# A change to a kernel

A Trainium2 kernel in Tile. Each change is traced through the code before it is run; then its result is given, and at the end why.

## The inputs

From the reference program:

~~~python
D_MODEL = 1024
BATCH = 1
SEQ = 512
DEPTH = 1
GLA_HEADS = 4
GLA_DK = D_MODEL // 8
GLA_DV = D_MODEL // 4
GLA_RANK = 16
GLA_TAU = 16.0
GLA_CHUNK = 64
SWA_HEADS = 16
SWA_KV_HEADS = 2
SWA_HEAD_DIM = 64
SWA_WINDOW = 128
ROPE_DIM = SWA_HEAD_DIM // 4
ROPE_THETA = 500000.0
D_FF = -((-8 * D_MODEL) // (3 * 256)) * 256
GLA_QK = GLA_HEADS * GLA_DK
GLA_V = GLA_HEADS * GLA_DV
SWA_Q = SWA_HEADS * SWA_HEAD_DIM
SWA_KV = SWA_KV_HEADS * SWA_HEAD_DIM
SPLIT_SIZES = (GLA_QK, GLA_QK, GLA_V, GLA_V, GLA_RANK, SWA_Q, SWA_KV, SWA_KV, D_MODEL, D_MODEL)
D_IN = sum(SPLIT_SIZES)
SPLIT_POINTS = tuple(int(s) for s in np.cumsum(SPLIT_SIZES)[:-1])
DEEPNORM_ALPHA = (2.0 * DEPTH) ** 0.25
DEEPNORM_BETA = (8.0 * DEPTH) ** -0.25
LN_EPS = 1e-5
RMS_EPS = 1e-6
kernel_name = 'hybrid_gla_swa_sink_gated_deepnorm'
_drawn_inputs = setup_inputs
def setup_inputs(seed: int = 0) -> dict:
    key = jax.random.key(seed)
    ks = jax.random.split(key, 18)
    f32 = jnp.float32
    L = DEPTH
    def nrm(k, shape, fan_in, scale=1.0):
        return jax.random.normal(k, shape, f32) * (scale * fan_in ** -0.5)
    def gain(k, shape):
        return 1.0 + 0.02 * jax.random.normal(k, shape, f32)
    def bias(k, shape, s=0.02):
        return s * jax.random.normal(k, shape, f32)
    x = jax.random.normal(ks[0], (BATCH, SEQ, D_MODEL), f32)
    offset = jax.random.randint(ks[1], (BATCH, 1), 0, 1024, dtype=jnp.int32)
    positions = offset + jnp.arange(SEQ, dtype=jnp.int32)[None, :]
    return {
        'x': x,
        'positions': positions,
        'w_in': nrm(ks[2], (L, D_MODEL, D_IN), D_MODEL),
        'w_decay_up': nrm(ks[3], (L, GLA_RANK, GLA_QK), GLA_RANK),
        'b_decay': bias(ks[4], (L, GLA_QK), 0.1),
        'gla_norm_g': gain(ks[5], (L, GLA_DV)),
        'w_branch_a': nrm(ks[6], (L, GLA_V, D_MODEL), GLA_V),
        'w_branch_b': nrm(ks[7], (L, SWA_Q, D_MODEL), SWA_Q),
        'sinks': 0.5 * jax.random.normal(ks[8], (L, SWA_HEADS), f32),
        'w_out': nrm(ks[9], (L, D_MODEL, D_MODEL), D_MODEL, DEEPNORM_BETA),
        'ln1_g': gain(ks[10], (L, D_MODEL)),
        'ln1_b': bias(ks[11], (L, D_MODEL)),
        'w_ffn_gate': nrm(ks[12], (L, D_MODEL, D_FF), D_MODEL),
        'w_ffn_up': nrm(ks[13], (L, D_MODEL, D_FF), D_MODEL),
        'w_ffn_down': nrm(ks[14], (L, D_FF, D_MODEL), D_FF, DEEPNORM_BETA),
        'ln2_g': gain(ks[15], (L, D_MODEL)),
        'ln2_b': bias(ks[16], (L, D_MODEL)),
    }
def setup_inputs(seed=0):
    import zlib
    import numpy as np
    out = dict(_drawn_inputs(seed))
    spreads = {}
    factors = {'w_decay_up': 3.239,
     'b_decay': 7.814,
     'gla_norm_g': 22.529,
     'sinks': 200.0,
     'ln1_g': 2.799,
     'ln1_b': 2.708,
     'ln2_g': 23.417,
     'ln2_b': 23.384,
     'w_branch_b': 3.981}
    for name, (base, spread) in spreads.items():
        noise = np.random.default_rng([zlib.crc32(name.encode()), seed]).standard_normal(out[name].shape)
        drawn = base * np.exp(spread * noise) if base else spread * noise
        out[name] = __import__('jax').numpy.asarray(drawn.astype(out[name].dtype))
    for name, factor in factors.items():
        out[name] = (out[name] * factor).astype(out[name].dtype)
    return out
~~~

## The kernel

This version passes the check below.

~~~python
import math
from contextlib import ExitStack
import concourse.bass as bass
import concourse.tile as tile
from concourse import mybir
from concourse.masks import make_identity
from concourse._compat import with_exitstack
F32 = mybir.dt.float32
F32R = mybir.dt.float32r
I32 = mybir.dt.int32
AF = mybir.ActivationFunctionType
ALU = mybir.AluOpType
AX = mybir.AxisListType
P = 128
T = 512
D = 1024
NK = D // P
NT = T // P
FF = 2816
NF = FF // P
RANK = 16
DK = 128
DV = 256
HD = 64
ALPHA = 2.0 ** 0.25
LN_EPS = 1e-5
RMS_EPS = 1e-6
TAU = 16.0
NEG = -3.0e38
C_QA, C_KA, C_VA, C_RA, C_DL = 0, 512, 1024, 2048, 3072
C_QB, C_KB, C_GA, C_GB = 3088, 4112, 4368, 5392
@with_exitstack
def tile_decoder_layer(
    ctx: ExitStack,
    tc: tile.TileContext,
    x: bass.AP,
    positions: bass.AP,
    w_in: bass.AP,
    w_decay_up: bass.AP,
    b_decay: bass.AP,
    gla_norm_g: bass.AP,
    w_branch_a: bass.AP,
    w_branch_b: bass.AP,
    sinks: bass.AP,
    w_out: bass.AP,
    ln1_g: bass.AP,
    ln1_b: bass.AP,
    w_ffn_gate: bass.AP,
    w_ffn_up: bass.AP,
    w_ffn_down: bass.AP,
    ln2_g: bass.AP,
    ln2_b: bass.AP,
    rope: bass.AP,
    out: bass.AP,
):
    nc = tc.nc
    PE, ACT, DVE, POOL = nc.tensor, nc.scalar, nc.vector, nc.gpsimd
    const = ctx.enter_context(tc.tile_pool(name="const", bufs=1))
    pool = ctx.enter_context(tc.tile_pool(name="pool", bufs=1))
    small = ctx.enter_context(tc.tile_pool(name="small", bufs=6))
    psum = ctx.enter_context(tc.tile_pool(name="psum", bufs=4, space=bass.MemoryType.PSUM))
    def big(name):
        return pool.tile([P, NK, T], F32R, tag="big", name=name, bufs=2)
    def hold(name, dt=F32):
        return pool.tile([P, 512], dt, tag="hold", name=name, bufs=44)
    def scratch(name, dt=F32):
        return pool.tile([P, 512], dt, tag="scratch", name=name, bufs=12)
    def stat(name, n):
        return small.tile([P, n], F32, tag=f"st{n}", name=name)
    def ps_mm(name):
        return psum.tile([P, 512], F32, tag="mm", name=name)
    def ps_at(name):
        return psum.tile([P, 512], F32, tag="at", name=name)
    xv, ov = x[0], out[0]
    wi = w_in[0]
    def cols(w, c0, n=256):
        v = w.rearrange("(k p) c -> p k c", p=P)
        return [v[:, k : k + 1024 // n, c0 : c0 + n] for k in range(0, NK, 1024 // n)]
    def rows(w, k0, nk, c0):
        v = w.rearrange("(k p) c -> p k c", p=P)
        return [v[:, k : k + 2, c0 : c0 + 512] for k in range(k0, k0 + nk, 2)]
    units = []
    index = {}
    def plan(key, srcs):
        index[key] = (len(units), len(srcs), srcs[0].shape[2])
        for s in srcs:
            units.append((key, s))
    plan("kv", cols(wi, C_KB))
    for j in range(4):
        plan(("qb", j), cols(wi, C_QB + 256 * j))
    for j in range(2):
        plan(("va", j), rows(wi, 0, NK, C_VA + 512 * j))
    for j in range(2):
        plan(("ka", j), cols(wi, C_KA + 256 * j))
    for j in range(2):
        plan(("qa", j), cols(wi, C_QA + 256 * j))
    for j in range(4):
        plan(("r", j), cols(wi, C_RA + 256 * j))
    for j in range(4):
        plan(("gb", j), cols(wi, C_GB + 256 * j))
    for j in range(4):
        plan(("bb", j), cols(w_branch_b[0], 256 * j))
    for j in range(4):
        plan(("ga", j), cols(wi, C_GA + 256 * j))
    for j in range(4):
        plan(("ba", j), cols(w_branch_a[0], 256 * j))
    for j in range(2):
        plan(("wo", j), rows(w_out[0], 0, NK, 512 * j))
    for j in range(NF // 2):
        plan(("fg", j), cols(w_ffn_gate[0], 256 * j))
        plan(("fu", j), cols(w_ffn_up[0], 256 * j))
    for j in range(2):
        plan(("dn", j), rows(w_ffn_down[0], 0, NF, 512 * j))
    AHEAD = 3
    NRAW = 3
    raws, ready = [], []
    def fetch_to(n):
        while len(raws) < min(n, len(units)):
            i = len(raws)
            src = units[i][1]
            raw = pool.tile([P, 1024], F32, tag="raw", name=f"raw{i}", bufs=NRAW)
            nc.sync.dma_start(raw.rearrange("p (a b) -> p a b", b=src.shape[2]), src)
            raws.append(raw)
    def prep_to(n):
        while len(ready) < min(n, len(units)):
            i = len(ready)
            fetch_to(i + 1)
            raw = raws[i]
            wh = pool.tile([P, 1024], F32R, tag="wh", name=f"wh{i}", bufs=5)
            wl = pool.tile([P, 1024], F32R, tag="wl", name=f"wl{i}", bufs=5)
            ACT.copy(wh, raw)
            DVE.tensor_tensor(wl, raw, wh.bitcast(F32), ALU.subtract)
            ready.append((wh, wl))
            fetch_to(i + NRAW)
    def weight(key, k, c0, n):
        first, cnt, width = index[key]
        per = 1024 // width
        i = first + k // per
        prep_to(i + 1 + AHEAD)
        wh, wl = ready[i]
        s = slice((k % per) * width + c0, (k % per) * width + c0 + n)
        return wh[:, s], wl[:, s]
    ident = const.tile([P, P], F32, tag="ident", name="ident")
    make_identity(nc, ident)
    wd = [hold(f"wd{i}", F32R) for i in range(2)]
    for i in range(2):
        POOL.memset(wd[i].bitcast(F32), 0.0)
    mask = const.tile([P, 2, P], F32, tag="mask", name="mask")
    POOL.memset(mask, 0.0)
    POOL.affine_select(out=mask[:, 0, :], in_=mask[:, 0, :], compare_op=ALU.is_gt, fill=NEG,
                       base=0, pattern=[[1, P]], channel_multiplier=-1)
    POOL.affine_select(out=mask[:, 1, :], in_=mask[:, 1, :], compare_op=ALU.is_ge, fill=NEG,
                       base=0, pattern=[[-1, P]], channel_multiplier=1)
    ones = hold("ones")
    POOL.memset(ones, 1.0)
    POOL.memset(ones.rearrange("p (c t) -> p c t", t=P)[:, :, 0:1], 0.0)
    bdec = const.tile([P, 4], F32, tag="bdec", name="bdec")
    gng = const.tile([P, 2], F32, tag="gng", name="gng")
    sink = const.tile([P, 16], F32, tag="sink", name="sink")
    ropec = const.tile([P, 2], F32, tag="ropec", name="ropec")
    xh, xl = big("xh"), big("xl")
    def split_evac(src, dh, dl):
        ACT.copy(dh, src)
        DVE.tensor_tensor(dl, src, dh.bitcast(F32), ALU.subtract)
    def transpose_in(src, t, dh, dl, tag):
        ts = slice(t * P, (t + 1) * P)
        for kg in range(2):
            pt = ps_at(f"pt_{tag}{t}_{kg}")
            for kk in range(4):
                PE.transpose(pt[:, kk * P : (kk + 1) * P], src[kg][:, kk * P : (kk + 1) * P], ident)
            ks_ = slice(4 * kg, 4 * kg + 4)
            split_evac(pt.rearrange("p (k t) -> p k t", t=P), dh[:, ks_, ts], dl[:, ks_, ts])
    def load_x(t):
        xr = [scratch(f"x{t}_{i}") for i in range(2)]
        for i in range(2):
            nc.sync.dma_start(xr[i], xv[t * P : (t + 1) * P, i * 512 : (i + 1) * 512])
        return xr
    def feat_tile(ps, key, m, dh, dl, n0=0, n1=T):
        i = 0
        for k in range(NK):
            h, l = weight(key, k, m * P, P)
            for w, d in ((h, dh), (h, dl), (l, dh)):
                PE.matmul(ps[:, n0:n1], w, d[k][:, n0:n1] if isinstance(d, list) else d[:, k, n0:n1],
                          start=i == 0, stop=i == 3 * NK - 1)
                i += 1
    nc.scalar.preload_act_table(AF.Sin)
    xr = [load_x(0), load_x(1)]
    fetch_to(2)
    wraw = scratch("wlow").rearrange("p (k c) -> p k c", k=16)
    nc.sync.dma_start(wraw[:, 0:NK, 0:16], wi[:, C_DL : C_DL + RANK].rearrange("(k p) c -> p k c", p=P))
    xr += [load_x(2), load_x(3)]
    fetch_to(3)
    nc.sync.dma_start(ropec, rope)
    posi = scratch("posi", I32)
    nc.sync.dma_start(posi, positions.broadcast_to([P, T]))
    ur = scratch("upraw")
    for i in range(6):
        nc.sync.dma_start(ur[16 * i : 16 * i + 16], w_decay_up[0])
    nc.sync.dma_start(bdec, b_decay[0].rearrange("(h p) -> p h", p=P))
    nc.sync.dma_start(sink, sinks.broadcast_to([P, 16]))
    nc.sync.dma_start(gng, gla_norm_g[0].rearrange("(h p) -> p h", p=P))
    pk, pv, pd = ps_mm("pk"), ps_mm("pv"), ps_mm("pd")
    for half in range(2):
        transpose_in(xr[2 * half], 2 * half, xh, xl, "x")
        transpose_in(xr[2 * half + 1], 2 * half + 1, xh, xl, "x")
        n0, n1 = 256 * half, 256 * half + 256
        if half == 0:
            prep_to(2)
        feat_tile(pk, "kv", 0, xh, xl, n0, n1)
        if half == 0:
            for i in range(2):
                w = wd[i].rearrange("p (k c) -> p k c", k=4)
                wr = wraw[:, 4 * i : 4 * i + 4, 0:16]
                ACT.copy(w[:, :, 0:16], wr)
                DVE.tensor_tensor(w[:, :, 16:32], wr, w[:, :, 0:16].bitcast(F32), ALU.subtract)
        feat_tile(pv, "kv", 1, xh, xl, n0, n1)
        for k in range(NK):
            w = wd[k // 4][:, (k % 4) * P : (k % 4 + 1) * P]
            PE.matmul(pd[:, n0:n1], w, xh[:, k, n0:n1], start=k == 0, stop=False)
            PE.matmul(pd[:, n0:n1], w, xl[:, k, n0:n1], start=False, stop=k == NK - 1)
    rcos, rsin = hold("rcos"), hold("rsin")
    ang, turns = scratch("ang"), scratch("turns")
    magic = 1.5 * 2.0 ** 23
    c1, c2 = 6.25, 0.03125
    c3 = math.floor((2 * math.pi - c1 - c2) * 2 ** 17) / 2 ** 17
    c4 = 2 * math.pi - c1 - c2 - c3
    PI = 3.1415925
    DVE.tensor_copy(ang, posi)
    DVE.tensor_scalar(ang, ang, ropec[:, 0:1], None, ALU.mult)
    DVE.tensor_scalar(turns, ang, 1.0 / (2 * math.pi), magic, ALU.mult, ALU.add)
    DVE.tensor_scalar(turns, turns, -magic, None, ALU.add)
    for c in (c1, c2, c3, c4):
        DVE.scalar_tensor_tensor(ang, turns, -c, ang, ALU.mult, ALU.add)
    DVE.tensor_scalar(rsin, ang, PI, -PI, ALU.min, ALU.max)
    ACT.activation(rsin, rsin, AF.Sin)
    DVE.tensor_scalar(rsin, rsin, ropec[:, 1:2], None, ALU.mult)
    DVE.tensor_scalar(turns, ang, math.pi / 2, -2 * math.pi, ALU.is_gt, ALU.mult)
    DVE.scalar_tensor_tensor(rcos, ang, math.pi / 2, turns, ALU.add, ALU.add)
    DVE.tensor_scalar(rcos, rcos, PI, -PI, ALU.min, ALU.max)
    ACT.activation(rcos, rcos, AF.Sin)
    swap = [*range(8, 16), *range(0, 8), *range(16, 32)]
    def rotate(ps, name, scale):
        qs = scratch(f"{name}s")
        ACT.mul(qs, ps, scale)
        sh = scratch(f"{name}h")
        DVE.stream_shuffle(sh, qs, swap)
        POOL.tensor_tensor(qs, qs, rcos, ALU.mult)
        POOL.tensor_tensor(sh, sh, rsin, ALU.mult)
        DVE.tensor_tensor(qs, qs, sh, ALU.add)
        return qs
    LO, HI = slice(0, HD), slice(HD, P)
    kph = [hold(f"kph{i}", F32R) for i in range(2)]
    kpl = [hold(f"kpl{i}", F32R) for i in range(2)]
    vtok = hold("vtok")
    kr = rotate(pk, "kr", 1.0)
    for kv, own, oth in ((0, LO, HI), (1, HI, LO)):
        ACT.copy(kph[kv][own], kr[own])
        ACT.copy(kph[kv][oth], kr[own])
        DVE.tensor_tensor(kpl[kv][own], kr[own], kph[kv][own].bitcast(F32), ALU.subtract)
        DVE.tensor_tensor(kpl[kv][oth], kr[own], kph[kv][own].bitcast(F32), ALU.subtract)
    vf = scratch("vf")
    ACT.copy(vf, pv)
    def transpose_v():
        pvt = ps_at("pvt")
        for b in range(NT):
            PE.transpose(pvt[:, b * P : (b + 1) * P], vf[:, b * P : (b + 1) * P], ident)
        ACT.copy(vtok, pvt)
    qp = []
    def swa_query(j, m):
        pq = ps_mm(f"pq{j}_{m}")
        feat_tile(pq, ("qb", j), m, xh, xl)
        qr = rotate(pq, f"qr{j}_{m}", 0.125)
        for own, oth in ((LO, HI), (HI, LO)):
            t = hold(f"qp{len(qp)}", F32R)
            ACT.copy(t[own], qr[own])
            DVE.tensor_tensor(t[oth], qr[own], t[own].bitcast(F32), ALU.subtract)
            qp.append(t)
    obh, obl = [], []
    def swa_scores(g, b):
        kv = g // 2
        nb = 1 if b == 0 else 2
        nk = nb * P
        k0 = (b + 1 - nb) * P
        if b == 0:
            for a in range(2):
                obh.append(hold(f"obh{2 * g + a}", F32R))
                obl.append(hold(f"obl{2 * g + a}", F32R))
        mk = mask.rearrange("p a k -> p (a k)")[:, (2 - nb) * P :]
        hp = 4 // nb
        mx = stat(f"mx{g}_{b}", 4)
        sk = sink[:, 4 * g : 4 * g + 4]
        S = []
        for h0 in range(0, 4, hp):
            pt = ps_at(f"sc{g}_{b}_{h0}").rearrange("p (h k) -> p h k", h=hp)
            st = scratch(f"S{g}_{b}_{h0}").rearrange("p (h k) -> p h k", h=hp)
            for h in range(hp):
                q = qp[4 * g + h0 + h][:, b * P : (b + 1) * P]
                PE.matmul(pt[:, h, :], q, kph[kv][:, k0 : k0 + nk], start=True, stop=False)
                PE.matmul(pt[:, h, :], q, kpl[kv][:, k0 : k0 + nk], start=False, stop=True)
            for h in range(hp):
                S.append(st[:, h, :])
                DVE.tensor_tensor_reduce(st[:, h, :], pt[:, h, :], mk, 1.0, sk[:, h0 + h : h0 + h + 1],
                                         ALU.add, ALU.max, mx[:, h0 + h : h0 + h + 1])
        nm = stat(f"nm{g}_{b}", 4)
        DVE.tensor_scalar(nm, mx, -1.0, None, ALU.mult)
        es = stat(f"es{g}_{b}", 4)
        DVE.tensor_tensor(es, sk, mx, ALU.subtract)
        den = stat(f"den{g}_{b}", 4)
        for h in range(4):
            ACT.activation(S[h], S[h], AF.Exp, bias=nm[:, h : h + 1], accum_out=den[:, h : h + 1])
        ACT.activation(es, es, AF.Exp)
        DVE.tensor_tensor(den, den, es, ALU.add)
        DVE.reciprocal(den, den)
        for h in range(4):
            DVE.tensor_scalar(S[h], S[h], den[:, h : h + 1], None, ALU.mult)
        return S, nb
    def swa_values(g, b, S, nb):
        kv = g // 2
        PT = []
        for n in range(nb):
            pt = ps_at(f"pp{g}_{b}_{n}")
            for h in range(4):
                PE.transpose(pt[:, h * P : (h + 1) * P], S[h][:, n * P : (n + 1) * P], ident)
            d = scratch(f"PT{g}_{b}_{n}")
            if n == 0:
                ACT.copy(d, pt)
            else:
                DVE.tensor_copy(d, pt)
            PT.append(d.rearrange("p (h q) -> p h q", h=4))
        po = ps_at(f"po{g}_{b}").rearrange("p (a q) -> p a q", q=P)
        for n in range(nb):
            for par in range(2):
                blk = b + 1 - nb + n
                PE.matmul(po[par * HD : (par + 1) * HD, 0:2, :],
                          vtok[:, blk * P + kv * HD : blk * P + (kv + 1) * HD],
                          PT[n][:, par::2, :], start=n == 0, stop=n == nb - 1)
        bs = slice(b * P, (b + 1) * P)
        for a in range(2):
            split_evac(po[:, a, :], obh[2 * g + a][:, bs], obl[2 * g + a][:, bs])
    va = [[None] * 2 for c in range(NT)]
    def gla_values(j):
        for c in range(NT):
            va[c][j] = hold(f"va{c}_{j}")
        pa = [ps_mm(f"pva{j}_{c}") for c in range(NT)]
        for k in range(NK):
            h, l = weight(("va", j), k, 0, 512)
            for c in range(NT):
                cs = slice(c * P, (c + 1) * P)
                for i, (d, w) in enumerate(((xh, h), (xl, h), (xh, l))):
                    PE.matmul(pa[c], d[:, k, cs], w, start=k == 0 and i == 0, stop=k == NK - 1 and i == 2)
            if k == NK - 1:
                for c in range(NT):
                    ACT.copy(va[c][j], pa[c])
            if k % 2:
                yield
    def low_rank():
        ds_ = hold("dstack", F32R)
        ACT.copy(ds_[0:32], pd[0:32])
        ACT.copy(ds_[64:96], pd[0:32])
        DVE.tensor_tensor(ds_[32:64], pd[0:32], ds_[0:32].bitcast(F32), ALU.subtract)
        us = hold("upstack", F32R)
        ACT.copy(us[0:96], ur[0:96])
        DVE.tensor_tensor(us[64:96], ur[64:96], us[64:96].bitcast(F32), ALU.subtract)
        return ds_, us
    ks, qs, fdec, kt = [None] * 4, [None] * 4, [None] * 4, [None] * 4
    def decay(h, ds_, us):
        pz = ps_at(f"pz{h}")
        PE.matmul(pz, us[0:96, h * P : (h + 1) * P], ds_[0:96], start=True, stop=True)
        bd = bdec[:, h : h + 1]
        e, zm = scratch(f"e{h}"), scratch(f"zm{h}")
        ACT.activation(e, pz, AF.Abs, bias=bd)
        DVE.tensor_scalar(zm, pz, bd, 0.0, ALU.add, ALU.min)
        ACT.activation(e, e, AF.Exp, scale=-1.0)
        ACT.activation(e, e, AF.Ln, bias=1.0)
        POOL.tensor_tensor(zm, zm, e, ALU.subtract)
        DVE.tensor_tensor_scan(e, ones, zm, 0.0, ALU.mult, ALU.add)
        ev = e.rearrange("p (c t) -> p c t", t=P)
        mid, last = ev[:, :, 63:64], ev[:, :, 127:128]
        f = stat(f"f{h}", 4)
        DVE.tensor_tensor(f.unsqueeze(2), last, mid, ALU.subtract)
        DVE.tensor_tensor(f[:, 0:3].unsqueeze(2), f[:, 0:3].unsqueeze(2), mid[:, 1:4], ALU.add)
        fd = const.tile([P, 4], F32, tag=f"fd{h}", name=f"fd{h}")
        ACT.activation(fd, f, AF.Exp, scale=1.0 / TAU)
        fdec[h] = fd
        POOL.tensor_tensor(zm.rearrange("p (c t) -> p c t", t=P), ev, mid.broadcast_to([P, 4, P]), ALU.subtract)
        ks[h], qs[h] = hold(f"ks{h}"), hold(f"qs{h}")
        ACT.activation(ks[h], zm, AF.Exp, scale=-1.0 / TAU)
        ACT.activation(qs[h], zm, AF.Exp, scale=1.0 / TAU)
    def gla_key(h):
        ps = ps_mm(f"pka{h}")
        feat_tile(ps, ("ka", h // 2), h % 2, xh, xl)
        DVE.tensor_tensor(ks[h], ps, ks[h], ALU.mult)
    def gla_key_turn(h):
        pt = ps_at(f"pkt{h}")
        for c in range(NT):
            PE.transpose(pt[:, c * P : (c + 1) * P], ks[h][:, c * P : (c + 1) * P], ident)
        kt[h] = hold(f"kt{h}")
        ACT.copy(kt[h], pt)
    def gla_query(h):
        ps = ps_mm(f"pqa{h}")
        feat_tile(ps, ("qa", h // 2), h % 2, xh, xl)
        DVE.scalar_tensor_tensor(qs[h], ps, DK ** -0.5, qs[h], ALU.mult, ALU.mult)
    oah, oal = [None] * NK, [None] * NK
    rs = [None] * NK
    sc, orow = [None] * 4, [None] * 4
    ss = const.tile([P, 4, NT], F32, tag="ss", name="ss")
    def silu_r(i):
        ps = ps_mm(f"pr{i}")
        feat_tile(ps, ("r", i // 2), i % 2, xh, xl)
        rs[i] = hold(f"rs{i}")
        ACT.activation(rs[i], ps, AF.Sigmoid)
        DVE.tensor_tensor(rs[i], ps, rs[i], ALU.mult)
    def rsqrt(v, n, name):
        y, w = stat(f"y{name}", n), stat(f"w{name}", n)
        ACT.activation(y, v, AF.Sqrt)
        DVE.reciprocal(y, y)
        DVE.tensor_tensor(w, y, y, ALU.mult)
        DVE.tensor_tensor(w, w, v, ALU.mult)
        DVE.tensor_scalar(w, w, -0.5, 1.5, ALU.mult, ALU.add)
        DVE.tensor_tensor(y, y, w, ALU.mult)
        return y
    def value(h, c):
        return va[c][h // 2][:, (h % 2) * DV : (h % 2 + 1) * DV]
    St = [[None] * NT for h in range(4)]
    def gla_states(h):
        pt = ps_at(f"gs{h}")
        for c in range(NT):
            cs = slice(c * P, (c + 1) * P)
            PE.matmul(pt[:, cs], ks[h][:, cs], qs[h][:, cs], start=True, stop=True)
        sc[h] = hold(f"gsc{h}")
        ACT.copy(sc[h], pt)
        scv = sc[h].rearrange("p (c t) -> p c t", t=P)
        POOL.affine_select(out=scv, in_=scv, compare_op=ALU.is_ge, fill=0.0, base=0,
                           pattern=[[0, NT], [1, P]], channel_multiplier=-1)
        pk_ = [ps_at(f"gk{h}_{i}") for i in range(2)]
        for c in range(NT - 1):
            p = pk_[c // 2][:, (c % 2) * DV : (c % 2 + 1) * DV]
            PE.matmul(p, kt[h][:, c * P : (c + 1) * P], value(h, c), start=True, stop=True)
            S2 = pool.tile([P, DV], F32, tag="state", name=f"state{h}_{c}", bufs=6)
            f = fdec[h][:, c : c + 1]
            if c == 0:
                DVE.tensor_scalar(S2, p, f, None, ALU.mult)
            else:
                DVE.tensor_tensor(S2, p, St[h][c], ALU.add)
                DVE.tensor_scalar(S2, S2, f, None, ALU.mult)
            St[h][c + 1] = S2
    def gla_rows(h):
        orow[h] = [hold(f"or{h}_{i}") for i in range(2)]
        for i in range(2):
            po = ps_at(f"go{h}_{i}")
            for cc in range(2):
                c = 2 * i + cc
                cs = slice(c * P, (c + 1) * P)
                o = po[:, cc * DV : (cc + 1) * DV]
                PE.matmul(o, sc[h][:, cs], value(h, c), start=True, stop=c == 0)
                if c:
                    PE.matmul(o, qs[h][:, cs], St[h][c], start=False, stop=True)
            DVE.tensor_copy(orow[h][i], po)
            for cc in range(2):
                sq = pool.tile([P, DV], F32, tag="sq", name=f"sq{h}_{i}_{cc}", bufs=1)
                ACT.activation(sq, orow[h][i][:, cc * DV : (cc + 1) * DV], AF.Square,
                               accum_out=ss[:, h, 2 * i + cc : 2 * i + cc + 1])
    def gla_norm():
        v = stat("vrms", 16)
        DVE.tensor_scalar(v, ss.rearrange("p h c -> p (h c)"), 1.0 / DV, RMS_EPS, ALU.mult, ALU.add)
        return rsqrt(v, 16, "rms")
    def gla_out(h, y):
        for c in range(NT):
            oc = orow[h][c // 2][:, (c % 2) * DV : (c % 2 + 1) * DV]
            DVE.tensor_scalar(oc, oc, y[:, 4 * h + c : 4 * h + c + 1], None, ALU.mult)
        for d in range(2):
            i = 2 * h + d
            pt = ps_at(f"pot{h}_{d}")
            for c in range(NT):
                oc = orow[h][c // 2][:, (c % 2) * DV + d * P : (c % 2) * DV + (d + 1) * P]
                PE.transpose(pt[:, c * P : (c + 1) * P], oc, ident)
            DVE.scalar_tensor_tensor(rs[i], pt, gng[:, d : d + 1], rs[i], ALU.mult, ALU.mult)
            oah[i], oal[i] = hold(f"oah{i}", F32R), hold(f"oal{i}", F32R)
            ACT.copy(oah[i], rs[i])
            POOL.tensor_tensor(oal[i], rs[i], oah[i].bitcast(F32), ALU.subtract)
    gate = []
    def gate_b(i):
        ps = ps_mm(f"pgb{i}")
        feat_tile(ps, ("gb", i // 2), i % 2, xh, xl)
        t = hold(f"gb{i}")
        ACT.activation(t, ps, AF.Sigmoid)
        gate.append(t)
    LAG = 1
    todo = [(g, b) for g in range(4) for b in range(NT)]
    pend = []
    def swa_step():
        if todo:
            u = todo.pop(0)
            pend.append((*u, *swa_scores(*u)))
        if len(pend) > LAG or (pend and not todo):
            swa_values(*pend.pop(0))
    swa_query(0, 0)
    transpose_v()
    swa_query(0, 1)
    ds_, us = low_rank()
    for j in range(1, 4):
        for m in range(2):
            swa_query(j, m)
            swa_step()
    for j in range(2):
        for i, _ in enumerate(gla_values(j)):
            swa_step()
            if i % 2 == 1:
                decay(2 * j + i // 2, ds_, us)
    for h in range(4):
        gla_key(h)
        if h:
            gla_key_turn(h - 1)
        swa_step()
    for h in range(4):
        gla_query(h)
        if h == 0:
            gla_key_turn(3)
        if todo or pend:
            swa_step()
        if h > 1:
            gla_states(h - 2)
    silu_r(0)
    gla_rows(0)
    gla_states(2)
    silu_r(1)
    gla_rows(1)
    gla_states(3)
    silu_r(2)
    gla_rows(2)
    silu_r(3)
    gla_rows(3)
    for i in range(4, 8):
        silu_r(i)
    y = gla_norm()
    for i in range(8):
        gate_b(i)
        if i % 2:
            gla_out(i // 2, y)
    for j in range(4):
        for m in range(2):
            ps = ps_mm(f"pbb{j}_{m}")
            feat_tile(ps, ("bb", j), m, obh, obl)
            DVE.tensor_tensor(gate[2 * j + m], ps, gate[2 * j + m], ALU.mult)
    gate_a = []
    for j in range(4):
        for m in range(2):
            ps = ps_mm(f"pga{j}_{m}")
            feat_tile(ps, ("ga", j), m, xh, xl)
            t = hold(f"ga{j}_{m}")
            ACT.activation(t, ps, AF.Sigmoid)
            gate_a.append(t)
    mh, ml = [], []
    for j in range(4):
        for m in range(2):
            i = 2 * j + m
            ps = ps_mm(f"pba{j}_{m}")
            feat_tile(ps, ("ba", j), m, oah, oal)
            DVE.tensor_tensor(gate_a[i], ps, gate_a[i], ALU.mult)
            DVE.tensor_tensor(gate[i], gate[i], gate_a[i], ALU.add)
            th, tl = hold(f"mh{i}", F32R), hold(f"ml{i}", F32R)
            ACT.copy(th, gate[i])
            POOL.tensor_tensor(tl, gate[i], th.bitcast(F32), ALU.subtract)
            mh.append(th)
            ml.append(tl)
    def vec_bcast(v, name):
        ts = [hold(f"{name}{i}") for i in range(2)]
        for i in range(2):
            nc.gpsimd.dma_start(ts[i], v[:, i * 512 : (i + 1) * 512].broadcast_to([P, 512]))
        return ts
    res = [[hold(f"res{t}_{i}") for i in range(2)] for t in range(NT)]
    for t in range(NT):
        for i in range(2):
            nc.gpsimd.dma_start(res[t][i], xv[t * P : (t + 1) * P, i * 512 : (i + 1) * 512])
    g1, b1 = vec_bcast(ln1_g, "g1"), vec_bcast(ln1_b, "b1")
    def norm_part(ps, t, i, stats):
        DVE.scalar_tensor_tensor(res[t][i], res[t][i], ALPHA, ps, ALU.mult, ALU.add)
        DVE.bn_stats(stats[:, i, :], res[t][i])
    def norm_end(t, stats, g, b, name):
        mv = stat(f"mv{name}{t}", 2)
        DVE.bn_aggr(mv, stats)
        v = stat(f"lv{name}{t}", 1)
        DVE.tensor_scalar(v, mv[:, 1:2], LN_EPS, None, ALU.add)
        y = rsqrt(v, 1, f"{name}{t}")
        for i in range(2):
            DVE.scalar_tensor_tensor(res[t][i], res[t][i], mv[:, 0:1], g[i], ALU.subtract, ALU.mult)
            DVE.scalar_tensor_tensor(res[t][i], res[t][i], y, b[i], ALU.mult, ALU.add)
    def new_stats(name):
        return [const.tile([P, 2, 6], F32, tag=f"bn{name}{t}", name=f"bn{name}{t}") for t in range(NT)]
    st1 = new_stats("a")
    pw = [ps_mm(f"pw{t}") for t in range(NT)]
    for k in range(NK):
        h, l = weight(("wo", 0), k, 0, 512)
        for t in range(NT):
            ts = slice(t * P, (t + 1) * P)
            for i, (d, w) in enumerate(((mh, h), (ml, h), (mh, l))):
                PE.matmul(pw[t], d[k][:, ts], w, start=k == 0 and i == 0, stop=k == NK - 1 and i == 2)
    for t in range(NT):
        norm_part(pw[t], t, 0, st1[t])
    wo = [weight(("wo", 1), k, 0, 512) for k in range(NK)]
    h1h, h1l = big("h1h"), big("h1l")
    for t in range(NT):
        ps = ps_mm(f"pw1_{t}")
        ts = slice(t * P, (t + 1) * P)
        n = 0
        for k in range(NK):
            for d, w in ((mh, wo[k][0]), (ml, wo[k][0]), (mh, wo[k][1])):
                PE.matmul(ps, d[k][:, ts], w, start=n == 0, stop=n == 3 * NK - 1)
                n += 1
        norm_part(ps, t, 1, st1[t])
        norm_end(t, st1[t], g1, b1, "a")
        transpose_in(res[t], t, h1h, h1l, "h")
    ah, al = [], []
    for j in range(NF // 2):
        for m in range(2):
            f = 2 * j + m
            pg, pu = ps_mm(f"pg{f}"), ps_mm(f"pu{f}")
            halves = ((0, 256), (256, 512)) if j == 0 else ((0, 512),)
            for n0, n1 in halves:
                feat_tile(pg, ("fg", j), m, h1h, h1l, n0, n1)
            for n0, n1 in halves:
                feat_tile(pu, ("fu", j), m, h1h, h1l, n0, n1)
            s = scratch(f"sg{f}")
            ACT.activation(s, pg, AF.Sigmoid)
            DVE.tensor_tensor(s, pg, s, ALU.mult)
            DVE.tensor_tensor(s, pu, s, ALU.mult)
            new = hold if f < 18 else scratch
            th, tl = new(f"ah{f}", F32R), new(f"al{f}", F32R)
            ACT.copy(th, s)
            POOL.tensor_tensor(tl, s, th.bitcast(F32), ALU.subtract)
            ah.append(th)
            al.append(tl)
    g2, b2 = vec_bcast(ln2_g, "g2"), vec_bcast(ln2_b, "b2")
    st2 = new_stats("b")
    def down(i, k, t, pw, h, l):
        ts = slice(t * P, (t + 1) * P)
        for n, (d, w) in enumerate(((ah, h), (al, h), (ah, l))):
            PE.matmul(pw[t], d[k][:, ts], w, start=k == 0 and n == 0, stop=k == NF - 1 and n == 2)
    for i in range(2):
        pw = [ps_mm(f"pdn{i}_{t}") for t in range(NT)]
        split = NF - 8 * i
        for k in range(split):
            h, l = weight(("dn", i), k, 0, 512)
            for t in range(NT):
                down(i, k, t, pw, h, l)
        last = [weight(("dn", i), k, 0, 512) for k in range(split, NF)]
        for t in range(NT):
            for k in range(split, NF):
                down(i, k, t, pw, *last[k - split])
            norm_part(pw[t], t, i, st2[t])
            if i:
                norm_end(t, st2[t], g2, b2, "b")
                nc.sync.dma_start(ov[t * P : (t + 1) * P, 0:512], res[t][0])
                nc.scalar.dma_start(ov[t * P : (t + 1) * P, 512:D], res[t][1])
_INS = ["x", "positions", "w_in", "w_decay_up", "b_decay", "gla_norm_g", "w_branch_a", "w_branch_b",
        "sinks", "w_out", "ln1_g", "ln1_b", "w_ffn_gate", "w_ffn_up", "w_ffn_down", "ln2_g", "ln2_b"]
def rope_constants():
    import numpy as np
    c = np.zeros((P, 2), np.float32)
    for p in range(P):
        d = p % HD
        if d < 16:
            c[p, 0] = np.float32(500000.0 ** (-(d % 8) / 8.0))
            c[p, 1] = -1.0 if d < 8 else 1.0
    return c
def kernel(**inputs):
    import numpy as np
    import concourse.bacc as bacc
    from concourse.bass_utils import run_bass_kernel_spmd
    nc = bacc.Bacc("TRN2", target_bir_lowering=False, num_devices=1)
    arrays, args = {}, []
    feed = [(n, np.ascontiguousarray(inputs[n])) for n in _INS] + [("rope", rope_constants())]
    for name, a in feed:
        arrays[f"in_{name}_dram"] = a
        args.append(nc.dram_tensor(f"in_{name}_dram", a.shape, mybir.dt.from_np(a.dtype), kind="ExternalInput").ap())
    args.append(nc.dram_tensor("out_0_dram", (1, T, D), F32, kind="ExternalOutput").ap())
    with tile.TileContext(nc, schedule_with_timeline_sim=True) as tc:
        tile_decoder_layer(tc, *args)
    r = run_bass_kernel_spmd(nc, [arrays], core_ids=[0])
    return r.results[0]["out_0_dram"]
~~~

## The check

Each version is built for the chip and then run in the instruction-level simulator with its race detector on. The run must end, and the outputs must be finite and agree with the reference within bounds. A version can fail by a data race, a semaphore race, a deadlock, NaN or inf, wrong values, a read of memory that it has not written, or a refusal by the build. The simulator fills memory that was never written with NaN and refuses most reads of bytes that still belong to an earlier tile. Tile gives a tile its slot at its first write; tiles of one tag take their slots in the order in which the code first writes them, while other ready work may be reordered; a deadlock over slots is found when the kernel is built.

## Change 1, to the kernel above

~~~diff
--- before.py
+++ after.py
@@ -62,9 +62,9 @@
     def big(name):
         return pool.tile([P, NK, T], F32R, tag="big", name=name, bufs=2)
     def hold(name, dt=F32):
-        return pool.tile([P, 512], dt, tag="hold", name=name, bufs=44)
+        return pool.tile([P, 512], dt, tag="hold", name=name, bufs=42)
     def scratch(name, dt=F32):
-        return pool.tile([P, 512], dt, tag="scratch", name=name, bufs=12)
+        return pool.tile([P, 512], dt, tag="scratch", name=name, bufs=14)
     def stat(name, n):
         return small.tile([P, n], F32, tag=f"st{n}", name=name)
     def ps_mm(name):
@@ -485,7 +485,7 @@
         t = hold(f"gb{i}")
         ACT.activation(t, ps, AF.Sigmoid)
         gate.append(t)
-    LAG = 1
+    LAG = 2
     todo = [(g, b) for g in range(4) for b in range(NT)]
     pend = []
     def swa_step():
~~~

### Trace

1. The hunks.
- `hold`: `bufs` 44 to 42; tag "hold", [128,512] 4-byte tiles, 2 KiB per partition.
- `scratch`: `bufs` 12 to 14; tag "scratch", same size.
- `LAG` 1 to 2: `swa_values` runs one `swa_step` later; touches the lifetimes of `S`, `PT`, `qp`, `obh`/`obl`, `vtok`, and PSUM tag "at".

2. Space. 56 slots × 2 KiB = 112 KiB before and after. No growth.

3. `swa_step` schedule, LAG=2. Calls: 6 in the query loop, 8 in `gla_values`, 4 in `gla_key`, up to 4 in `gla_query`. Calls 1 and 2 score only. Call n (3..16) scores unit n and values unit n-2. Call 16 empties `todo` and pops unit 14; call 17 pops 15, call 18 pops 16, the last call of the key loop. All 16 units are valued, long before `feat_tile(ps, ("bb", j), m, obh, obl)`. Scoring calls do not move, so `qp[4*g+h0+h]` exists as before. `obh`/`obl` for g are first written in `split_evac` of (g,0), still in the order g = 0..3.

4. Scratch. Units with b>0 hold 2 `S` tiles; b=0 holds 1 (hp=4). Worst case: 3 units = 6 `S`, plus 2 `PT`, plus `ur` until `low_rank`, plus `qs`/`sh` of `rotate` or `e`/`zm` of `decay`: about 11 of 14. The FFN holds `ah18..21`, `al18..21` = 8 plus `sg`: 9. Both fit. PSUM "at" tiles of `swa_scores` are read inside the same call, so LAG adds none; `stat` tiles also end inside `swa_scores`.

5. Hold, attention phase: does 42 suffice? After query loop (call 6): `ones`, `kph`/`kpl` 4, `vtok`, `dstack`, `upstack` = 8 (`wd` and `rcos`/`rsin` are dead); `qp` 16 less group 0's 4 = 12; `ob` 4. 24 in all.
End of j=0 (call 10): base 8, `qp` 8, `ob` at most 12, `va` 4, `ks`/`qs` 4 = 36.
End of j=1 (call 14, scoring (3,1), valuing (2,3)): base 8, `qp` 4, `ob` 12 written, `va` 8, `ks`/`qs` 8 = 40. After `decay(3)`, `ones`, `dstack`, `upstack` die: 37.
Key loop: call 15 writes `ob` g3: 41. `kt0` is written before call 16: 42. Call 16 scores (3,3) and frees `qp` 4 and `kph[1]`/`kpl[1]`. Correction: `kph[0]`/`kpl[0]` die after g=1 (call 8), so these counts are 2 lower, peak 40. Under 42.

6. Hold, GLA phase. After call 18: `ob` 16, `va` 8, `ks`, `qs`, `kt0..2` = 35, `kt3` 36. `gla_states(h)` writes `gsc`, kills `ks[h]` and `kt[h]`: transient 37, down to 34 after h=0,1.
`silu_r(0)` 35; `gla_rows(0)` adds 2 `or`, frees `gsc0`, `qs0`: transient 37, then 35. `gla_states(2)` 34; `rs1` 35; rows(1) frees `gsc1`, `qs1` and four `va[c][0]`: 31. states(3) 30; `rs2` 31; rows(2) 31; `rs3` 32; rows(3) 28. Check: `ob` 16 + `rs` 4 + `or` 8 = 28. `rs4..7`: 32.

7. Gate loop. Each pair adds 2 `gb`, 4 `oah`/`oal`, frees 2 `rs` and 2 `or`. In `gla_out`, both `or` tiles are read by the d=1 transposes, which need no hold slot. Pair 0: 34, `oah0`/`oal0` 36, `rs0` freed 35, `or` freed 33, 35, then 34. Net +2 per pair. Pair 3 starts at 38: 40, transient 42 at `oal6` with `rs6` still being read, ends at 40 (`ob` 16, `gb` 8, `oa` 16). Is 42 of 42 enough? `oal6` is the 42nd tile and gets the last slot; `POOL.tensor_tensor(oal[i], rs[i], ...)` then frees `rs6`, and the transposes free `or3`.

8. Branch phase. `ga0` is the 41st; all `ob` die at the last "bb" matmul, earlier in PE order than the "ga" matmuls: 24 + 8 = 32. "ba": each i adds `mh`, `ml`, frees `gate_a[i]`, `gate[i]`: 32 to 34. Then `oa` dies: `mh`/`ml` 16, `res` 8, `g1`/`b1` 4 = 28. With `oa` still live it would be 44, so those DMAs wait for slots, which the "ba" matmuls release without needing `res`.

9. FFN. `new = hold if f < 18`: 36 tiles `ah`/`al`, all read by `down` at the end. `res[t][i]` (8 tiles) carries the residual: `norm_part(pw[t], t, i, st2[t])` reads it after all k of `down`. 36 + 8 = 44, which matches the old `bufs=44` exactly. `mh`, `ml`, `g1`, `b1` are dead. With 42: `ah0..al16` take 34 slots, plus 8 = 42. `ah17` finds none.
Can a slot free? `ah[k]` is read in `down(0,...)` and again in `down(1,...)`. Pass i=0 has `split = 22`, so its k=17 matmuls read `ah[17]`, and matmuls start and complete in program order, as the Trainium skill's PSUM page states; i=1 is behind them. `res` is freed only by the output DMA after `norm_end(..., "b")`, which needs all of `down`. So `ACT.copy(th, s)` for f=17 waits on a release that depends on itself. The two extra scratch slots do not help, since the threshold 18 is unchanged.

10. Weighing. LAG=2, scratch and the earlier hold peaks (40, 42) close. The FFN needs 44 live hold tiles against 42 slots, on every schedule; the cycle through `ah17` should be found as a slot deadlock when the kernel is built.

Verdict before the run: it deadlocks (chance of passing: 3 in 100).

### Result

The version deadlocked.

~~~text
DeadlockException: Deadlock detected!
Tile ah17_5645 (needed by I-5647, InstTensorCopy from kernel.py::629) is waiting for a slot of tag 'hold' of pool 'pool' (bufs=42); all of that tag's slots are held by ah0_4419, ah10_5167, ah11_5225, ah12_5307, ah13_5365, ah14_5447, ah15_5505, ah16_5587, ah1_4525, ah2_4607, ah3_4665, ah4_4747, ah5_4805, ah6_4887, ah7_4945, ah8_5027, ah9_5085, al0_4420, al10_5168, al11_5226, al12_5308, al13_5366, al14_5448, al15_5506, al16_5588, al1_4526, al2_4608, al3_4666, al4_4748, al5_4806, al6_4888, al7_4946, al8_5028, al9_5086, res0_0_3879, res0_1_3880, res1_0_3881, res1_1_3882, res2_0_3883, res2_1_3884,  [cut]
Tile wh131_6245 (needed by I-6247, InstTensorCopy from kernel.py::131) is waiting for a slot of tag 'wh' of pool 'pool' (bufs=5); all of that tag's slots are held by wh126_6095, wh127_6125, wh128_6155, wh129_6185, wh130_6215.
Tile pdn1_0_6283 (needed by I-6293, InstMatmult from kernel.py::638) is waiting for a slot of tag 'mm' of pool 'psum' (bufs=4); all of that tag's slots are held by pdn0_0_5941, pdn0_1_5942, pdn0_2_5943, pdn0_3_5944.
Tile raw134_6291 (needed by I-6292, InstDMACopy from kernel.py::122) is waiting for a slot of tag 'raw' of pool 'pool' (bufs=3); all of that tag's slots are held by raw131_6189, raw132_6219, raw133_6249.
If the tiles on a line above must be live at the same time, raise bufs= for their tag or give some of them another tag.
  line 677, in kernel: with tile.TileContext(nc, schedule_with_timeline_sim=True) as tc:
~~~

## Trying a fix

Step 9 found it: `ah17` is refused because `ah0..ah16`, `al0..al16` and eight `res` tiles fill `bufs=42`. The listing is cut after `res2_1`. The `wh`, `mm` and `raw` lines follow from it. One more `ah`/`al` pair must move to the enlarged scratch tag.

~~~diff
--- before.py
+++ after.py
@@ -625,5 +625,5 @@
             DVE.tensor_tensor(s, pg, s, ALU.mult)
             DVE.tensor_tensor(s, pu, s, ALU.mult)
-            new = hold if f < 18 else scratch
+            new = hold if f < 17 else scratch
             th, tl = new(f"ah{f}", F32R), new(f"al{f}", F32R)
             ACT.copy(th, s)
~~~

Hold now needs 34 plus 8 `res`, exactly 42. Scratch keeps 10 tiles for f=17..21, leaving 4 of 14 for `sg`, as before. `g2`/`b2` need four hold slots: pass i=1 finishes k<14 for every t before the first `norm_end`, releasing 28. Space is unchanged. Earlier phases are untouched, and the scheduler had already passed them; the remaining risk is zero slack in hold. Chance of passing: 95 in 100.

The patched version passed the check.

The run confirms that moving `ah17` and `al17` to "scratch" closes the slot cycle; it was in the simulator, not on a chip. The patch cures the fault for the check. It gives up no line of the change, but the pair takes the two "scratch" slots that the change added. Giving "hold" 44 slots and "scratch" 12 should serve too, in the same space, but it takes back two of the three changed lines; no run shown tests it.

## Why change 1 failed

Tiles that must be live together cannot outnumber the `bufs` of their tag. The rule rests on the code and on the message, which lists holders whose release waits on the refused tile. In the passing kernel the threshold in `new = hold if f < 18 else scratch` was sized to the old slot count of "hold" with nothing to spare, and that exact fit protected these lines.

On a chip. The build stops while the instructions are being ordered, so no program exists and nothing reaches a chip.

The trace in hindsight. The verdict before the run was right, and step 9 decided it. Step 3, "call 16 empties `todo` and pops unit 14; call 17 pops 15, call 18 pops 16", is right: one pop per call. Step 1 is false in naming `qp`: those tiles are last read in `swa_scores`, and its calls do not move. Step 5 counts `kph[0]`/`kpl[0]` too long and corrects itself to 40. Its other 40, at the end of j=1, is too high as well: `ones`, `dstack` and `upstack` are last read before `ks[3]` and `qs[3]` are written. Step 4 is false in "plus `ur` until `low_rank`" within the worst case: `low_rank()` comes before the first `swa_step()`. In code order the `qs`/`sh` and `e`/`zm` tiles are also last read before the next `swa_step()`, and the popped unit's `S` tiles before its second `PT` tile is written, so the peak there is 6 + 1 = 7, not "about 11". The failing message shows that ordering reached the FFN, and the patched version passed with 42 slots, which settles the 42-of-42 doubt of step 7. Both cases of "transient 37" in step 6 are one too high: `ks[h]` is last read before `ACT.copy(sc[h], pt)`, and `gsc0` and `qs0` are last read before the second `or` tile is written, so each peak is 36. Step 8 also overcounts: in code order the `ob` tiles are dead before `ga0`, which is then the 25th tile and not the 41st; `gate_a[i]` is last read before `mh` is written, so "ba" peaks at 33; and the `res` tiles are first written after `ml7`, when `oa` is already dead, so the 44 of that step does not arise. Step 9 leaves out the four "hold" tiles of `g2` and `b2`, which the forecast of the try adds. Its reason for pass i=1 standing behind pass i=0 is also wrong: the program order of matmuls on the chip does not bind Tile, which may reorder ready work. What holds pass i=1 back is the "mm" tag: the message shows `pdn1_0` waiting for a slot while `pdn0_0` to `pdn0_3` hold all four, and those are released only after `norm_part`, which needs the matmul that reads `ah[17]`.

To carry over. When `bufs` of a shared tag is lowered, count that tag's live tiles in every phase, including phases the diff does not touch, and look for constants such as `f < 18` that were sized to the old count.
